# A change to a kernel

A Trainium2 kernel in raw Bass. Each change is traced through the code before it is run; then its result is given, and at the end why.

## The inputs

From the reference program:

~~~python
D_MODEL = 1024
BATCH = 1
SEQ = 1024
DEPTH = 2
CHUNK = 64
SSD_HEADS = 16
SSD_HEAD_DIM = 64
SSD_INNER = SSD_HEADS * SSD_HEAD_DIM
SSD_GROUPS = 2
SSD_STATE = 128
SSD_CONV = 4
SSD_CHUNK = CHUNK
SSD_CONV_DIM = SSD_INNER + 2 * SSD_GROUPS * SSD_STATE
SGU_BLOCK = 128
SGU_GROUPS = 8
SGU_WIDTH = 1024
SGU_GROUP_DIM = SGU_WIDTH // SGU_GROUPS
EVEN_IN = SSD_INNER + SSD_CONV_DIM + SSD_HEADS + 2 * SGU_WIDTH
EVEN_MIX = SSD_INNER + SGU_WIDTH
DIFF_HEADS = 8
DIFF_HEAD_DIM = 64
DIFF_V_DIM = 2 * DIFF_HEAD_DIM
DIFF_QK = DIFF_HEADS * 2 * DIFF_HEAD_DIM
Q_BLOCK = 128
D_FF = 4 * D_MODEL
DEEPNORM_ALPHA = (2 * DEPTH) ** 0.25
DEEPNORM_BETA = (8 * DEPTH) ** -0.25
N_EVEN = (DEPTH + 1) // 2
N_ODD = DEPTH // 2
LN_EPS = 1e-5
kernel_name = 'hybrid_ssd_sgu_diffattn_deepnorm'
~~~

The reference program's inputs, by name, type and shape:

~~~text
x: float32 [1, 1024, 1024]
even_w_in: float32 [1, 1024, 4624]
even_conv_w: float32 [1, 4, 1536]
even_conv_b: float32 [1, 1536]
even_dt_bias: float32 [1, 16]
even_a_log: float32 [1, 16]
even_d: float32 [1, 16]
even_ssd_norm_w: float32 [1, 1024]
even_sgu_ln_g: float32 [1, 1024]
even_sgu_ln_b: float32 [1, 1024]
even_sgu_w: float32 [1, 8, 128, 128]
even_sgu_b: float32 [1, 8, 128]
even_w_out: float32 [1, 2048, 1024]
odd_w_qkv: float32 [1, 1024, 3072]
odd_lambda_q1: float32 [1, 64]
odd_lambda_k1: float32 [1, 64]
odd_lambda_q2: float32 [1, 64]
odd_lambda_k2: float32 [1, 64]
odd_subln_w: float32 [1, 128]
odd_w_out: float32 [1, 1024, 1024]
ln_mix_g: float32 [2, 1024]
ln_mix_b: float32 [2, 1024]
ln_ffn_g: float32 [2, 1024]
ln_ffn_b: float32 [2, 1024]
mlp_w_up: float32 [2, 1024, 4096]
mlp_w_down: float32 [2, 4096, 1024]
~~~

## The kernel

This version passes the check below. Parts that the changes do not touch are left out, as marked.

~~~python
import math
from contextlib import ExitStack, contextmanager
import concourse.bass as bass
from concourse import mybir
F32 = mybir.dt.float32
F32R = mybir.dt.float32r
ALU = mybir.AluOpType
ACT = mybir.ActivationFunctionType
P = 128
D = 1024
SEQ = 1024
KT = D // P
TT = SEQ // P
HALF = 512
F_FF = 4 * D
HEADS = 16
HPT = 2
GROUPS = 2
TPG = KT // GROUPS
CONV = 4
CHUNK = 64
QK = D
SGU_G = 8
DIFF_H = 8
ALPHA = 4.0 ** 0.25
EPS = 1e-5
# ... lines 27 to 32 stand in the diff
COL_DT = COL_C + GROUPS * P
COL_U = COL_DT + HEADS
COL_V = COL_U + D
N_DT, N_SSD = 0, 1
SSD_TILES = 2 + 2 * TPG
N_SGU = N_SSD + GROUPS * SSD_TILES
N_MLP0 = N_SGU + SGU_G
N_ATT = N_MLP0 + F_FF // P
N_MLP1 = N_ATT + 3 * DIFF_H
N_END = N_MLP1 + F_FF // P
Q_SSD = 0
Q_V = Q_SSD + KT
Q_SGU = Q_V + KT
Q_MLP0 = Q_SGU + SGU_G
Q_ATT = Q_MLP0 + F_FF // P
Q_MLP1 = Q_ATT + DIFF_H
Q_END = Q_MLP1 + F_FF // P
# ... lines 50 to 62 stand in the diff
    def __call__(self, ins):
        ins.then_inc(self.sem, 1)
        self.k += 1
        self.eng.wait_ge(self.sem, self.off + self.k)
    @contextmanager
    def loop(self, times, steps):
        with self.eng.Fori(0, times) as i:
            off, k = self.off, self.k
            if steps:
                self.off = self.off + i * steps
            yield i
            assert self.k - k == steps, (self.k - k, steps)
            self.off, self.k = off, k + steps * times
class Index:
    def __init__(self, at, off=0, half=0):
        self.at, self.off, self.half = at, off, half
    def __add__(self, k):
        return Index(self.at + k, self.off, self.half)
    def count(self, k, per=1):
        return self.off * per + (self.at * per + k)
    @property
    def slot(self):
# ... lines 85 to 94 stand in the diff
        return ctx.enter_context(nc.semaphore(name))
    act_hi = sb("act_hi", [P, KT, SEQ], F32R)
    act_lo = sb("act_lo", [P, KT, SEQ], F32R)
    hid_hi = sb("hid_hi", [P, 2, SEQ], F32R)
    hid_lo = sb("hid_lo", [P, 2, SEQ], F32R)
    wu_raw = sb("wu_raw", [P, 2, KT, P])
    wu_hi = sb("wu_hi", [P, 2, KT, P], F32R)
    wu_lo = sb("wu_lo", [P, 2, KT, P], F32R)
    wd_raw = sb("wd_raw", [P, 2, D])
# ... lines 104 to 111 stand in the diff
    stats = sb("stats", [P, 2, 2, 6])
    moments = sb("moments", [P, 2, 4])
    rms = sb("rms", [P, GROUPS, TT])
# ... lines 115 to 180 stand in the diff
    small_in = sem("small_in")
    consts = sem("consts")
# ... lines 183 to 185 left out
    wu_split = sem("wu_split")
    wd_in = [sem("wd_in0"), sem("wd_in1")]
    wd_rounded = sem("wd_rounded")
    wd_split = sem("wd_split")
    up_done = sem("up_done")
    up_free = sem("up_free")
    dn_done = sem("dn_done")
    dn_free = sem("dn_free")
    hid_rounded = sem("hid_rounded")
    hid_ready = sem("hid_ready")
# ... lines 196 to 210 left out
    hid_rounded_att = sem("hid_rounded_att")
# ... lines 212 to 252 left out
    qkv_rounded = sem("qkv_rounded")
    vt_done = sem("vt_done")
# ... lines 255 to 260 stand in the diff
    attn_ready = sem("attn_ready")
    pt_done = sem("pt_done")
    pt_rounded = sem("pt_rounded")
    pt_ready = sem("pt_ready")
    o_done = sem("o_done")
# ... lines 266 to 271 stand in the diff
    w_qkv, w_out1 = t["odd_w_qkv"][0], t["odd_w_out"][0]
    x_tok = t["x"][0].rearrange("(t p) d -> p t d", p=P)
# ... lines 274 to 276 left out
    def eight(ps):
        return ps[:, :].rearrange("p (k n) -> p k n", k=KT)
# ... lines 279 to 286 left out
    def ln_load(eng, number, gname, bname, l):
        eng.wait_ge(ln_done, TT * number)
        eng.dma_start(gam[:, :], t[gname][l].partition_broadcast(P)).then_inc(ln_in, 16)
        eng.dma_start(bet[:, :], t[bname][l].partition_broadcast(P)).then_inc(ln_in, 16)
    def wait_piece(eng, p):
        if p % 4 == 3:
# ... lines 293 to 298 stand in the diff
        def load(n, w, col):
            if n.at >= 2:
                sp_.wait_ge(wu_split, n.count(-1))
            sp_.dma_start(wu_raw[:, n.slot], w.rearrange("(k p) n -> p k n", p=P)[:, :, bass.ds(col, P)]
                          ).then_inc(wu_in[n.slot], 16)
        for i in range(4):
            sp_.dma_start(big[:, 2 * i:2 * i + 2, :], x_tok[:, 2 * i:2 * i + 2, :]).then_inc(x_in[i], 16)
# ... lines 306 to 327 left out
    def _(pool):
        def strip(q, w, row):
            if q.at >= 2:
                pool.wait_ge(wd_split, q.count(-1))
            pool.dma_start(wd_raw[:, q.slot], w[bass.ds(row, P), :]).then_inc(wd_in[q.slot], 16)
# ... lines 333 to 371 left out
        with pool.Fori(0, SGU_G // 2) as i:
            for u in range(2):
# ... lines 374 to 376 left out
                pool.dma_start(bs[0:1, :], t["even_sgu_b"][0][bass.ds(g, 1), :]).then_inc(g_in, 16)
                nc.gpsimd.tensor_copy(v_g[:, :, :], big[:, :, bass.ds(g * P, P)]).then_inc(vg_ready, 1)
                strip(Index(Q_SGU + u, i * 2, i), w_out0, i * 2 * P + (D + u * P))
                pool.wait_ge(mix_done, g + 1)
        ln_load(pool, 1, "ln_mix_g", "ln_mix_b", 0)
        mlp_strips(pool, strip, 0, Q_MLP0)
# ... lines 383 to 392 stand in the diff
    @block.tensor
    def _(pe):
        mm = nc.tensor.matmul
        def three(ps, hi, lo, mhi, mlo, start, stop):
            mm(ps, hi, mhi, start=start, stop=False)
            mm(ps, hi, mlo, start=False, stop=False)
            return mm(ps, lo, mhi, start=False, stop=stop)
        def up(n):
            pe.wait_ge(wu_split, n.count(1))
            for b in range(2):
                if n.at >= 2:
                    pe.wait_ge(up_free, n.count(b - 3, 2))
                for k in range(KT):
                    cut = slice(b * HALF, (b + 1) * HALF)
                    last = three(up_ps[n.slot][:, cut], wu_hi[:, n.slot, k, :], wu_lo[:, n.slot, k, :],
                                 act_hi[:, k, cut], act_lo[:, k, cut], k == 0, k == KT - 1)
                last.then_inc(up_done, 1)
        def down(d, width, q, h):
            pe.wait_ge(wd_split, q.count(width))
            for s in range(TT):
                if 8 * d.at + s >= 2:
                    pe.wait_ge(dn_free, d.count(s - 1, TT))
                for c in range(width):
                    if s == 0:
                        pe.wait_ge(hid_ready, h.count(c + 1))
                    w, row, tok = (q + c).slot, (c if width == 2 else q.slot), slice(s * P, (s + 1) * P)
                    for st, mv in ((hid_hi, wd_hi), (hid_hi, wd_lo), (hid_lo, wd_hi)):
                        for b in range(2):
                            cut = slice(b * HALF, (b + 1) * HALF)
                            last = mm(dn_ps[s % 2][:, cut], st[:, row, tok], mv[:, w, cut],
                                      start=(c == 0 and (st, mv) == (hid_hi, wd_hi)),
                                      stop=(c == width - 1 and st is hid_lo))
                last.then_inc(dn_done, 1)
# ... lines 426 to 540 left out
        with pe.Fori(0, SGU_G // 2) as i:
            for u in range(2):
# ... lines 543 to 549 left out
                nc.tensor.transpose(dn_ps[0][:, 0:P], ws[:, :], ident[:, :]).then_inc(ws_t, 1)
                for b in range(2):
                    mm(dn_ps[1][:, b * HALF:(b + 1) * HALF].rearrange("p (c t) -> p c t", t=P), ones[0:1, :],
                       bs[0:1, :].unsqueeze(1).broadcast_to([1, HALF // P, P]), start=True, stop=False,
                       skip_group_check=True)
                pe.wait_ge(ws_ready, g.count(1))
                pe.wait_ge(vg_ready, g.count(1))
                for b in range(TT):
                    last = mm(dn_ps[1][:, b * P:(b + 1) * P], v_g[:, b, :], wsT[:, :], start=False, stop=True,
                              skip_group_check=True)
                last.then_inc(mix_done, 1)
            down(Index(D_SGU, i), 2, Index(Q_SGU, i * 2, i), Index(KT, i * 2))
        def mlp(n0, q0, d0):
            with pe.Fori(0, F_FF // P // 2) as i:
                for u in range(2):
                    up(Index(n0 + u, i * 2, i))
                down(Index(d0, i), 2, Index(q0, i * 2, i), Index(q0 - KT, i * 2))
# ... lines 567 to 613 stand in the diff
    def _(act):
        fn = nc.scalar.activation
        def round_up_weights(n):
            act.wait_ge(wu_in[n.slot], n.filled())
            if n.at >= 2:
                act.wait_ge(up_done, n.count(-2, 2))
            fn(wu_hi[:, n.slot], wu_raw[:, n.slot], ACT.Copy).then_inc(wu_rounded, 1)
        def round_strip(q):
            act.wait_ge(wd_in[q.slot], q.filled())
            fn(wd_hi[:, q.slot], wd_raw[:, q.slot], ACT.Copy).then_inc(wd_rounded, 1)
# ... lines 624 to 733 left out
        with act.Fori(0, SGU_G // 2) as i:
            for u in range(2):
# ... lines 736 to 738 left out
                act.wait_ge(dn_done, Index(D_SGU, i).count(0, TT))
                round_strip(Index(Q_SGU + u, i * 2, i))
                act.wait_ge(hid_ready, h.count(0))
                for b in range(2):
                    act.wait_ge(up_done, n.count(b + 1, 2))
                    fn(u_t[:, b * HALF:(b + 1) * HALF], up_ps[n.slot][:, b * HALF:(b + 1) * HALF], ACT.Gelu
                       ).then_inc(up_free, 1)
                act.wait_ge(uy_ready, Index(u, i * 2).count(1))
                fn(hid_hi[:, u, :], u_t[:, :], ACT.Copy).then_inc(hid_rounded, 1)
        def mlp(n0, q0, d0, l):
            def turn(i, last):
                for u in range(2):
                    n = Index(n0 + u, i * 2, i)
                    h = Index(q0 - KT + u, i * 2)
                    tile = Index(l * (F_FF // P) + u, i * 2)
                    if not (last and u):
                        round_up_weights(n + 1)
                    act.wait_ge(dn_done, Index(d0, i).count(0, TT))
                    round_strip(Index(q0 + u, i * 2, i))
                    act.wait_ge(hid_ready, h.count(0))
                    for b in range(2):
                        cut = slice(b * HALF, (b + 1) * HALF)
                        act.wait_ge(up_done, n.count(b + 1, 2))
                        fn(relu_h[:, b, :], up_ps[n.slot][:, cut], ACT.Relu).then_inc(up_free, 1)
                        act.wait_ge(up_free, n.count(b + 1, 2))
# ... lines 764 to 769 left out
        def norm(number):
            deviation(number, 0)
            for s in range(TT):
                if s + 1 < TT:
                    deviation(number, s + 1)
                if number < 4:
                    round_act(number, s)
                    fn(acc[:, s, :], acc[:, s, :], ACT.Copy, scale=ALPHA).then_inc(acc_ready, 1)
# ... lines 778 to 813 stand in the diff
    @block.vector
    def _(dve):
        ts, tt, stt = nc.vector.tensor_scalar, nc.vector.tensor_tensor, nc.vector.scalar_tensor_tensor
        step = Chain(dve, dve_step)
        def split_up_weights(n):
            dve.wait_ge(wu_rounded, n.count(1))
            tt(wu_lo[:, n.slot], wu_raw[:, n.slot], wu_hi[:, n.slot], ALU.subtract).then_inc(wu_split, 1)
        def split_strip(q):
            dve.wait_ge(wd_rounded, q.count(1))
            tt(wd_lo[:, q.slot], wd_raw[:, q.slot], wd_hi[:, q.slot], ALU.subtract).then_inc(wd_split, 1)
# ... lines 824 to 827 left out
        def add_down(d, scale=None):
            for s in range(TT):
                dve.wait_ge(dn_done, d.count(s + 1, TT))
                if d.at:
                    dve.wait_ge(dn_free, d.count(s - TT + 1, TT))
                if scale is None:
                    ins = tt(acc[:, s, :], dn_ps[s % 2][:, :], acc[:, s, :], ALU.add)
                else:
                    ins = stt(acc[:, s, :], dn_ps[s % 2][:, :], scale(s), acc[:, s, :], ALU.mult, ALU.add)
                ins.then_inc(dn_free, 1)
        def norm(number, src, gain, bias):
            def variance(s):
                m = moments[:, s % 2]
                for b in range(2):
                    last = nc.vector.bn_stats(stats[:, s % 2, b, :], src[:, s, b * HALF:(b + 1) * HALF])
                step(last)
# ... lines 844 to 850 stand in the diff
            dve.wait_ge(ln_in, 32 * (number + 1))
            for s in range(TT):
# ... lines 853 to 855 left out
                dve.wait_ge(ln_std, TT * number + s + 1)
# ... lines 857 to 1007 left out
        def mlp(n0, q0, d0, l):
# ... lines 1009 to 1025 left out
            turns = F_FF // P // 2
            with dve.Fori(0, turns - l) as i:
                turn(i, False)
            if l:
                turn(turns - 1, True)
        n0_round = {N_MLP0: 1, N_MLP1: 3}
# ... lines 1032 to 1094 stand in the diff
_INS = ['x', 'even_w_in', 'even_conv_w', 'even_conv_b', 'even_dt_bias', 'even_a_log', 'even_d', 'even_ssd_norm_w',
        'even_sgu_ln_g', 'even_sgu_ln_b', 'even_sgu_w', 'even_sgu_b', 'even_w_out', 'odd_w_qkv', 'odd_lambda_q1',
        'odd_lambda_k1', 'odd_lambda_q2', 'odd_lambda_k2', 'odd_subln_w', 'odd_w_out', 'ln_mix_g', 'ln_mix_b',
# ... lines 1098 to 1112 left out
~~~

## The check

Each version is built for the chip and then run in the instruction-level simulator with its race detector on. The run must end, and the outputs must be finite and agree with the reference within bounds. A version can fail by a data race, a semaphore race, a deadlock, NaN or inf, wrong values, a read of memory that it has not written, or a refusal by the build. The simulator fills memory that was never written with NaN and refuses most reads of bytes that still belong to an earlier tile.

## Change 1, to the kernel above

~~~diff
--- before.py
+++ after.py
@@ -27,6 +27,7 @@
 LAMBDA_INIT = 0.8 - 0.6 * math.exp(-0.3)
 SCALE = 64 ** -0.5
 NEG = -1e30
+SHARED = 46400 // 4 + TT * D
 COL_Z, COL_X = 0, D
 COL_B = 2 * D
 COL_C = COL_B + GROUPS * P
@@ -50,13 +51,18 @@
 D_SSD = 0
 D_SGU = D_SSD + KT // 2
 D_MLP0 = D_SGU + SGU_G // 2
-D_ATT = D_MLP0 + F_FF // P // 2
-D_MLP1 = D_ATT + DIFF_H
+D_MLP1 = D_MLP0 + F_FF // P // 2
 D_END = D_MLP1 + F_FF // P // 2
 ROW_CW, ROW_CB, ROW_NW, ROW_SUB = 0, CONV * 12, CONV * 12 + 12, CONV * 12 + 20
 ROWS = ROW_SUB + 1
 SMALL = 11
 DA, ACS, DT, DECAY, CHUNKDECAY = range(5)
+ORDER = [7, 0, 6, 1, 5, 2, 4, 3]
+BLOCKS = TT + 1
+GROUP = ((0, 1, 6, 7), (2, 3, 4, 5))
+UP_AT = {0: (0, 0), 1: (0, 1), 2: (1, 0), 3: (1, 1), 5: (2, 0), 7: (2, 1)}
+UNITS = [(s, b) for gr in GROUP for s in gr for b in range(2)]
+UNITS_AT = {0: (0, 0), 1: (0, 3), 2: (3, 6), 3: (6, 8), 4: (8, 10), 5: (10, 12), 6: (12, 14), 7: (14, 16)}
 class Chain:
     def __init__(self, eng, sem):
         self.eng, self.sem, self.k, self.off = eng, sem, 0, 0
@@ -85,10 +91,10 @@
         return self.at % 2
     def filled(self):
         return self.half * 16 + 16 * (self.at // 2 + 1)
-def build(nc, t, out, upto=99):
+def build(nc, t, out):
     with ExitStack() as ctx:
-        program(nc, ctx, t, out, upto)
-def program(nc, ctx, t, out, upto):
+        program(nc, ctx, t, out)
+def program(nc, ctx, t, out):
     def sb(name, shape, dt=F32, at=None):
         return (at or ctx).enter_context(nc.sbuf_tensor(name, shape, dt))
     def sem(name):
@@ -104,8 +110,6 @@
     wd_hi = sb("wd_hi", [P, 2, D], F32R)
     wd_lo = sb("wd_lo", [P, 2, D], F32R)
     ident = sb("ident", [P, P])
-    upper = sb("upper", [P, P])
-    negmask = sb("negmask", [P, P])
     ones = sb("ones", [P, P])
     feat = sb("feat", [P, ROWS])
     skip = sb("skip", [P, KT])
@@ -115,66 +119,50 @@
     lam = sb("lam", [P, 8])
     cols = sb("cols", [P, 8])
     spare = sb("spare", [P, 1])
-    inv0 = sb("inv0", [P, TT])
+    inv0 = sb("inv0", [P, 2, TT])
     ostat = sb("ostat", [P, 3, TT])
-    big_at = ExitStack()
-    big = sb("big", [P, TT, D], F32, big_at)
-    big_at.close()
-    r1 = ExitStack()
-    q_hi, q_lo = (sb(f"q_{x}", [P, SEQ], F32R, r1) for x in ("hi", "lo"))
-    k_hi, k_lo = (sb(f"k_{x}", [P, SEQ], F32R, r1) for x in ("hi", "lo"))
-    v_hi, v_lo = (sb(f"v_{x}", [P, TT, P], F32R, r1) for x in ("hi", "lo"))
-    pt_hi, pt_lo = (sb(f"pt_{x}", [P, TT, P], F32R, r1) for x in ("hi", "lo"))
-    r1.close()
-    r1 = ExitStack()
-    relu_h = sb("relu_h", [P, 2, HALF], F32, r1)
-    sq_h = sb("sq_h", [P, 2, HALF], F32, r1)
-    gam = sb("gam", [P, D], F32, r1)
-    bet = sb("bet", [P, D], F32, r1)
-    r1.close()
-    keep_r1 = sb("keep_r1", [P, TT, D])
-    r2 = ExitStack()
-    par = sb("par", [P, TT, 5, HEADS], F32, r2)
-    parj = sb("parj", [P, TT, 5, HPT], F32, r2)
-    parf = sb("parf", [P, 8], F32, r2)
-    r2b = ExitStack()
-    cT = sb("cT", [P, SEQ], F32, r2b)
-    b_tok = sb("b_tok", [P, TT, P], F32, r2b)
-    cb = sb("cb", [P, SEQ], F32, r2b)
-    cin = sb("cin", [P, CONV - 1 + SEQ], F32, r2b)
-    xsT = sb("xsT", [P, SEQ], F32, r2b)
-    x_dt = sb("x_dt", [P, TT, P], F32, r2b)
-    x_dec = sb("x_dec", [P, TT, P], F32, r2b)
-    c_dec = sb("c_dec", [P, SEQ], F32, r2b)
-    mt = sb("mt", [P, SEQ], F32, r2b)
-    state = sb("state", [P, TT, P], F32, r2b)
-    r2b.close()
-    rows = sb("rows", [ROWS, P], F32, r2b)
-    d_rows = sb("d_rows", [KT, 2], F32, r2b)
-    d_rep = sb("d_rep", [KT, P], F32, r2b)
-    dtT = sb("dtT", [HEADS, SEQ], F32, r2b)
-    dtb = sb("dtb", [HEADS, 1], F32, r2b)
-    sp = sb("sp", [P, 8, P], F32, r2b)
-    a_row = sb("a_row", [P, HEADS], F32, r2b)
-    lrow = sb("lrow", [P, 4, 64], F32, r2b)
-    r2b.close()
-    r2.close()
+    def share(*tensors, at=None):
+        at = at or ctx
+        return [sb(name, shape, dt, at) for name, shape, dt in tensors]
+    at = ExitStack()
+    big, = share(("big", [P, TT, D], F32), at=at)
+    ssd_at = ExitStack()
+    upper, negmask, par, parj, parf = share(
+        ("upper", [P, P], F32),
+        ("negmask", [P, P], F32),
+        ("par", [P, TT, 5, HEADS], F32), ("parj", [P, TT, 5, HPT], F32), ("parf", [P, 8], F32), at=ssd_at)
+    tmp_at = ExitStack()
+    rows, d_rows, d_rep, dtT, dtb, sp, a_row, lrow = share(
+        ("rows", [ROWS, P], F32), ("d_rows", [KT, 2], F32), ("d_rep", [KT, P], F32), ("dtT", [HEADS, SEQ], F32),
+        ("dtb", [HEADS, 1], F32), ("sp", [P, 6, P], F32), ("a_row", [P, HEADS], F32), ("lrow", [P, 4, 64], F32),
+        at=tmp_at)
+    tmp_at.close()
+    cT, b_tok, cb, cin, xsT, x_dt, x_dec, c_dec, mt, state = share(
+        ("cT", [P, SEQ], F32), ("b_tok", [P, TT, P], F32), ("cb", [P, SEQ], F32), ("cin", [P, CONV - 1 + SEQ], F32),
+        ("xsT", [P, SEQ], F32), ("x_dt", [P, TT, P], F32), ("x_dec", [P, TT, P], F32), ("c_dec", [P, SEQ], F32),
+        ("mt", [P, SEQ], F32), ("state", [P, TT, P], F32), at=tmp_at)
+    tmp_at.close()
+    ssd_at.close()
+    vgam, vbet = share(("vgam", [P, D], F32), ("vbet", [P, D], F32), at=tmp_at)
+    tmp_at.close()
+    u_t, v_g, ws, wsT, bs = share(("u_t", [P, SEQ], F32), ("v_g", [P, TT, P], F32), ("ws", [P, P], F32),
+                                  ("wsT", [P, P], F32), ("bs", [P, P], F32), at=tmp_at)
+    tmp_at.close()
+    at.close()
+    relu_h, sq_h, gam, bet = share(("relu_h", [P, 2, HALF], F32), ("sq_h", [P, 2, HALF], F32),
+                                   ("gam", [P, D], F32), ("bet", [P, D], F32), at=at)
+    at.close()
+    q_hi, q_lo, k_hi, k_lo, v_hi, v_lo, pt_hi, pt_lo = share(
+        *[(f"{x}_{y}", [P, SEQ], F32R) for x in "qk" for y in ("hi", "lo")],
+        *[(f"{x}_{y}", [P, TT, P], F32R) for x in ("v", "pt") for y in ("hi", "lo")], at=at)
+    tab, e01 = share(("tab", [P, SEQ], F32), ("e01", [P, 2, BLOCKS * P], F32), at=at)
+    at.close()
+    sb("shared", [P, SHARED - TT * D])
     acc = sb("acc", [P, TT, D])
-    r3 = ExitStack()
-    vgam = sb("vgam", [P, D], F32, r3)
-    vbet = sb("vbet", [P, D], F32, r3)
-    r3.close()
-    r3 = ExitStack()
-    u_t = sb("u_t", [P, SEQ], F32, r3)
-    v_g = sb("v_g", [P, TT, P], F32, r3)
-    ws = sb("ws", [P, P], F32, r3)
-    wsT = sb("wsT", [P, P], F32, r3)
-    bs = sb("bs", [P, P], F32, r3)
-    r3.close()
-    r3 = ExitStack()
-    tab = sb("tab", [P, SEQ], F32, r3)
-    e01 = sb("e01", [P, 2, SEQ], F32, r3)
-    r3.close()
+    qs = ((q_hi, q_lo), (hid_hi[:, 1, :], hid_lo[:, 1, :]))
+    ks = ((k_hi, k_lo), (wd_hi[:, 1, :], wd_lo[:, 1, :]))
+    vT = wd_raw[:, 1, :]
+    osq = wd_raw[:, 1, 0:HALF]
     up_ps = [ctx.enter_context(nc.psum_tensor(f"up_ps{i}", [P, SEQ], F32)) for i in range(2)]
     dn_ps = [ctx.enter_context(nc.psum_tensor(f"dn_ps{i}", [P, SEQ], F32)) for i in range(2)]
     x_in = [sem(f"x_in{i}") for i in range(4)]
@@ -255,6 +243,12 @@
     vt_rounded = sem("vt_rounded")
     v_ready = sem("v_ready")
     s_done = sem("s_done")
+    ptb_done = sem("ptb_done")
+    ptb_rounded = sem("ptb_rounded")
+    ptb_ready = sem("ptb_ready")
+    o_read = sem("o_read")
+    du_done = sem("du_done")
+    du_free = sem("du_free")
     s_biased = sem("s_biased")
     negmax = sem("negmax")
     e_done = sem("e_done")
@@ -266,6 +260,7 @@
     osq_done = sem("osq_done")
     osum_done = sem("osum_done")
     os_dve = sem("os_dve")
+    os_ready = sem("os_ready")
     os_std = sem("os_std")
     out_sent = sem("out_sent")
     w_in, w_out0 = t["even_w_in"][0], t["even_w_out"][0]
@@ -293,6 +288,16 @@
             eng.wait_ge(v_done, TT * (p // 4 + 1))
         else:
             eng.wait_ge(v_piece, p // 4 * 3 + p % 4 + 1)
+    def ebuf(s):
+        w = (s + 1) * P
+        return slice(0, w) if s >= 4 else slice(BLOCKS * P - w, BLOCKS * P)
+    def four(ps):
+        return ps.rearrange("p (k n) -> p k n", k=4)
+    def hid_group(hid, gr):
+        pairs = hid[:, 0, :].rearrange("p (a n) -> p a n", n=2 * P)
+        return pairs[:, 0:4:3, :] if gr == 0 else pairs[:, 1:3, :]
+    def group_ps(ps, gr):
+        return ps.rearrange("p (a n) -> p a n", n=2 * P)
     block = ctx.enter_context(nc.Block())
     @block.sync
     def _(sp_):
@@ -383,10 +388,14 @@
         nc.gpsimd.iota(tab[:, :], pattern=[[-1, SEQ]], base=SEQ - P, channel_multiplier=1,
                        allow_small_or_imprecise_dtypes=True).then_inc(tab_iota, 1)
         ln_load(pool, 2, "ln_ffn_g", "ln_ffn_b", 0)
+        def att_strip(q, row):
+            pool.wait_ge(wd_split, q.count(0))
+            pool.dma_start(wd_raw[:, 0], w_out1[bass.ds(row, P), :]).then_inc(wd_in[q.slot], 16)
         with pool.Fori(0, DIFF_H // 2) as i:
             for u in range(2):
-                strip(Index(Q_ATT + u, i * 2, i), w_out1, i * 2 * P + u * P)
-        pool.wait_ge(dn_done, TT * D_MLP1)
+                att_strip(Index(Q_ATT + u, i * 2, i), i * 2 * P + u * P)
+        pool.wait_ge(du_done, 2 * TT * DIFF_H)
+        pool.wait_ge(wd_split, Q_MLP1)
         ln_load(pool, 3, "ln_mix_g", "ln_mix_b", 1)
         mlp_strips(pool, strip, 1, Q_MLP1)
         ln_load(pool, 4, "ln_ffn_g", "ln_ffn_b", 1)
@@ -567,47 +576,124 @@
         transposes(acc, 1)
         mlp(N_MLP0, Q_MLP0, D_MLP0)
         transposes(acc, 2)
-        with pe.Fori(0, DIFF_H // 2) as i:
+        pt_ps, o_ps = up_ps[0][:, 0:HALF], up_ps[0][:, HALF:SEQ]
+        fill_ps, unit_ps = up_ps[1][:, 0:HALF], up_ps[1][:, HALF:SEQ]
+        def up_half(n, b):
+            if b == 0:
+                pe.wait_ge(wu_split, n.count(1))
+            pe.wait_ge(up_free, n.count(b, 2))
+            for k in range(KT):
+                last = three(fill_ps, wu_hi[:, n.slot, k, :], wu_lo[:, n.slot, k, :],
+                             act_hi[:, k, b * HALF:(b + 1) * HALF], act_lo[:, k, b * HALF:(b + 1) * HALF],
+                             k == 0, k == KT - 1)
+            last.then_inc(up_done, 1)
+        def scores(parity, k):
+            s = ORDER[k]
+            width = (s + 1) * P
+            (qh, ql), (kh, kl) = qs[parity], ks[parity]
+            for m in range(2):
+                d = slice(m * 64, (m + 1) * 64)
+                for at in range(0, width, HALF):
+                    cut = slice(at, min(at + HALF, width))
+                    last = three(dn_ps[m][:, cut], qh[d, s * P:(s + 1) * P], ql[d, s * P:(s + 1) * P],
+                                 kh[d, cut], kl[d, cut], True, True)
+            last.then_inc(s_done, 1)
+        def units(H, at, to):
+            for x in range(at, to):
+                s, b = UNITS[x]
+                pe.wait_ge(du_free, H.count(x, 2 * TT)) if H.at or x else None
+                for st, mv in ((hid_hi, wd_hi), (hid_hi, wd_lo), (hid_lo, wd_hi)):
+                    last = mm(unit_ps, st[:, 0, s * P:(s + 1) * P], mv[:, 0, b * HALF:(b + 1) * HALF],
+                              start=(mv is wd_hi and st is hid_hi), stop=(st is hid_lo))
+                last.then_inc(du_done, 1)
+        def sums_of_squares(H, gr):
+            pe.wait_ge(osq_done, H.count(gr + 1, 2))
+            for c in range(4):
+                last = mm(unit_ps[:, c:c + 1], osq[:, c * P:(c + 1) * P], ones[:, 0:1], start=True, stop=True,
+                          skip_group_check=True)
+            last.then_inc(osum_done, 1)
+        def head(H, parity, n, down, more):
+            prev = H + -1
+            for k in range(TT):
+                s = ORDER[k]
+                K = k
+                if k < TT - 1 or more:
+                    pe.wait_ge(s_biased, H.count(K + 1, TT))
+                    if k == TT - 1:
+                        pe.wait_ge(up_free, n.count(4, 2))
+                        scores(1 - parity, 0)
+                    else:
+                        scores(parity, k + 1)
+                if k == 0:
+                    pe.wait_ge(up_free, n.count(0, 2))
+                    if down:
+                        pe.wait_ge(du_free, prev.count(0, 2 * TT)) if prev.at else None
+                    for c in range(TT):
+                        last = nc.tensor.transpose(up_ps[1][:, c * P:(c + 1) * P], vT[:, c * P:(c + 1) * P],
+                                                   ident[:, :])
+                    last.then_inc(vt_done, 1)
+                pe.wait_ge(attn_ready, H.count(K + 1, TT))
+                e = e01[:, 0, ebuf(s)]
+                for c in range(min(s + 1, 4)):
+                    last = nc.tensor.transpose(pt_ps[:, c * P:(c + 1) * P], e[:, c * P:(c + 1) * P], ident[:, :])
+                last.then_inc(pt_done, 1)
+                if k == 0:
+                    pe.wait_ge(v_ready, H.count(1))
+                    if down:
+                        sums_of_squares(prev, 1)
+                at, to = UNITS_AT[k] if down else (0, 0)
+                if k == 1 and down:
+                    pe.wait_ge(os_dve, prev.count(2, 2))
+                    pe.wait_ge(o_read, prev.count(2, 2))
+                    pe.wait_ge(wd_split, Index(Q_ATT - 1, H.off).count(H.at))
+                if k == 4:
+                    if down:
+                        pe.wait_ge(du_free, prev.count(8, 2 * TT))
+                    sums_of_squares(H, 0)
+                    if down:
+                        pe.wait_ge(os_dve, H.count(1, 2))
+                units(prev, at, min(at + 1, to))
+                if more and k in UP_AT:
+                    c, b = UP_AT[k]
+                    up_half(n + c, b)
+                if s >= 4:
+                    pe.wait_ge(pt_ready, H.count(K + 1, TT))
+                    for c in range(4, s + 1):
+                        last = nc.tensor.transpose(pt_ps[:, (c - 4) * P:(c - 3) * P], e[:, c * P:(c + 1) * P],
+                                                   ident[:, :])
+                    last.then_inc(ptb_done, 1)
+                units(prev, at + 1, min(at + 2, to))
+                if s < 4:
+                    pe.wait_ge(pt_ready, H.count(K + 1, TT))
+                if k == 4:
+                    pe.wait_ge(o_read, H.count(1, 2))
+                if k == 0 and down:
+                    pe.wait_ge(o_read, prev.count(2, 2))
+                col = GROUP[k // 4].index(s) * P
+                for c in range(s + 1):
+                    if c == 4:
+                        pe.wait_ge(ptb_ready, H.count(k // 2 + 1, 4))
+                    last = three(o_ps[:, col:col + P], v_hi[:, c, :], v_lo[:, c, :], pt_hi[:, c, :], pt_lo[:, c, :],
+                                 c == 0, c == s)
+                if k % 4 == 3:
+                    last.then_inc(o_done, 1)
+                units(prev, at + 2, to)
+        for c in range(3):
+            for b in range(2):
+                up_half(Index(N_ATT + c), b)
+        pe.wait_ge(up_free, 2 * N_ATT + 4)
+        scores(0, 0)
+        head(Index(0), 0, Index(N_ATT + 3), False, True)
+        with pe.Fori(0, DIFF_H // 2 - 1) as i:
             for u in range(2):
-                H = Index(u, i * 2)
-                for c in range(3):
-                    up(Index(N_ATT + 3 * u + c, i * 6, i * 3))
-                pe.wait_ge(up_free, Index(N_ATT + 3 * u + 2, i * 6, i * 3).count(2, 2))
-                pe.wait_ge(dn_free, Index(D_ATT + u, i * 2).count(0, TT))
-                for c in range(TT):
-                    last = nc.tensor.transpose(dn_ps[0][:, c * P:(c + 1) * P], e01[:, 0, c * P:(c + 1) * P], ident[:, :])
-                last.then_inc(vt_done, 1)
-                def scores(s):
-                    width = (s + 1) * P
-                    for m in range(2):
-                        d = slice(m * 64, (m + 1) * 64)
-                        for at in range(0, width, HALF):
-                            cut = slice(at, min(at + HALF, width))
-                            last = three(dn_ps[m][:, cut], q_hi[d, s * P:(s + 1) * P], q_lo[d, s * P:(s + 1) * P],
-                                         k_hi[d, cut], k_lo[d, cut], True, True)
-                    last.then_inc(s_done, 1)
-                pe.wait_ge(v_ready, H.count(1))
-                for s in range(TT):
-                    if s:
-                        pe.wait_ge(s_biased, H.count(s, TT))
-                    scores(s)
-                    pe.wait_ge(attn_ready, H.count(s + 1, TT))
-                    for c in range(s + 1):
-                        last = nc.tensor.transpose(up_ps[0][:, c * P:(c + 1) * P], e01[:, 0, c * P:(c + 1) * P],
-                                                   ident[:, :])
-                    last.then_inc(pt_done, 1)
-                    pe.wait_ge(pt_ready, H.count(s + 1, TT))
-                    for c in range(s + 1):
-                        last = three(up_ps[1][:, s * P:(s + 1) * P], v_hi[:, c, :], v_lo[:, c, :], pt_hi[:, c, :],
-                                     pt_lo[:, c, :], c == 0, c == s)
-                last.then_inc(o_done, 1)
-                pe.wait_ge(osq_done, H.count(1))
-                for s in range(TT):
-                    last = mm(up_ps[0][:, s:s + 1], e01[:, 0, s * P:(s + 1) * P], ones[:, 0:1], start=True, stop=True,
-                              skip_group_check=True)
-                last.then_inc(osum_done, 1)
-                pe.wait_ge(os_dve, H.count(1))
-                down(Index(D_ATT + u, i * 2), 1, Index(Q_ATT + u, i * 2, i), Index(Q_ATT - KT + u, i * 2))
+                head(Index(1 + u, i * 2), 1 - u, Index(N_ATT + 6 + 3 * u, i * 6, i * 3), True, True)
+        head(Index(DIFF_H - 1), 1, Index(N_MLP1), True, False)
+        last_head = Index(DIFF_H - 1)
+        pe.wait_ge(du_free, last_head.count(0, 2 * TT))
+        sums_of_squares(last_head, 1)
+        pe.wait_ge(os_dve, last_head.count(2, 2))
+        pe.wait_ge(wd_split, Q_MLP1)
+        units(last_head, 0, 2 * TT)
         transposes(acc, 3)
         mlp(N_MLP1, Q_MLP1, D_MLP1)
     @block.scalar
@@ -778,36 +864,76 @@
         norm(1)
         mlp(N_MLP0, Q_MLP0, D_MLP0, 0)
         norm(2)
-        with act.Fori(0, DIFF_H // 2) as i:
+        pt_ps, o_ps = up_ps[0][:, 0:HALF], up_ps[0][:, HALF:SEQ]
+        fill_ps = up_ps[1][:, 0:HALF]
+        def half_out(n, c, b, parity):
+            if c < 2:
+                act.wait_ge(up_done, (n + c).count(b + 1, 2))
+                fn((qs, ks)[c][parity][0][:, b * HALF:(b + 1) * HALF], fill_ps, ACT.Copy).then_inc(qkv_rounded, 1)
+        def weights(H, k, parity):
+            act.wait_ge(negmax, H.count(k + 1, TT))
+            for m in range(2):
+                e = e01[:, m, ebuf(ORDER[k])]
+                last = fn(e, e, ACT.Exp, bias=cols[:, 2 + m:3 + m], scale=SCALE, accum_out=cols[:, 4 + m:5 + m])
+            last.then_inc(e_done, 1)
+        def group_out(H, gr):
+            act.wait_ge(o_done, H.count(gr + 1, 2))
+            fn(osq, o_ps, ACT.Square).then_inc(osq_done, 1)
+            fn(hid_group(hid_hi, gr), group_ps(o_ps, gr), ACT.Copy, scale=feat[:, ROW_SUB:ROW_SUB + 1]
+               ).then_inc(hid_rounded_att, 1)
+        def deviations(H):
+            act.wait_ge(os_ready, H.count(1))
+            fn(ostat[:, 1, :], ostat[:, 1, :], ACT.Sqrt).then_inc(os_std, 1)
+        def head(H, parity, n, down, more, filled):
+            prev = H + -1
+            for k in range(TT):
+                if k and more and k - 1 in UP_AT:
+                    half_out(n, *UP_AT[k - 1], 1 - parity)
+                if k == 0:
+                    act.wait_ge(vt_done, H.count(1))
+                    fn(v_hi[:, :, :], eight(up_ps[1]), ACT.Copy).then_inc(vt_rounded, 1)
+                    if down:
+                        group_out(prev, 1)
+                if k == 4:
+                    group_out(H, 0)
+                act.wait_ge(pt_done, H.count(k + 1, TT))
+                w = min(ORDER[k] + 1, 4)
+                fn(pt_hi[:, 0:w, :], four(pt_ps)[:, 0:w, :], ACT.Copy).then_inc(pt_rounded, 1)
+                if k < TT - 1:
+                    weights(H, k + 1, parity)
+                elif more:
+                    weights(H + 1, 0, 1 - parity)
+                if k == 0 and down:
+                    deviations(prev)
+                    if prev.at:
+                        act.wait_ge(du_done, prev.count(0, 2 * TT))
+                    round_att_strip(prev)
+                if ORDER[k] >= 4:
+                    act.wait_ge(ptb_done, H.count(k // 2 + 1, 4))
+                    w = ORDER[k] + 1
+                    fn(pt_hi[:, 4:w, :], four(pt_ps)[:, 0:w - 4, :], ACT.Copy).then_inc(ptb_rounded, 1)
+                if more and k in UP_AT and UP_AT[k][1] == 0:
+                    round_up_weights(n + (UP_AT[k][0] + 1))
+        def round_att_strip(H):
+            q = Index(Q_ATT + H.at, H.off, H.half)
+            act.wait_ge(wd_in[q.slot], q.filled())
+            fn(wd_hi[:, 0], wd_raw[:, 0], ACT.Copy).then_inc(wd_rounded, 1)
+        for c in range(3):
+            n = Index(N_ATT)
+            round_up_weights(n + (c + 1))
+            for b in range(2):
+                half_out(n, c, b, 0)
+        weights(Index(0), 0, 0)
+        head(Index(0), 0, Index(N_ATT + 3), False, True, False)
+        with act.Fori(0, DIFF_H // 2 - 1) as i:
             for u in range(2):
-                H = Index(u, i * 2)
-                for c in range(3):
-                    n = Index(N_ATT + 3 * u + c, i * 6, i * 3)
-                    round_up_weights(n + 1)
-                    if c == 0:
-                        act.wait_ge(dn_done, Index(D_ATT + u - 1, i * 2).count(0, TT))
-                        round_strip(Index(Q_ATT + u, i * 2, i))
-                    if c < 2:
-                        for b in range(2):
-                            cut = slice(b * HALF, (b + 1) * HALF)
-                            act.wait_ge(up_done, n.count(b + 1, 2))
-                            fn((q_hi, k_hi)[c][:, cut], up_ps[n.slot][:, cut], ACT.Copy).then_inc(qkv_rounded, 1)
-                act.wait_ge(vt_done, H.count(1))
-                fn(v_hi[:, :, :], eight(dn_ps[0]), ACT.Copy).then_inc(vt_rounded, 1)
-                for s in range(TT):
-                    act.wait_ge(negmax, H.count(s + 1, TT))
-                    for m in range(2):
-                        e = e01[:, m, 0:(s + 1) * P]
-                        last = fn(e, e, ACT.Exp, bias=cols[:, 2 + m:3 + m], scale=SCALE, accum_out=cols[:, 4 + m:5 + m])
-                    last.then_inc(e_done, 1)
-                    act.wait_ge(pt_done, H.count(s + 1, TT))
-                    fn(pt_hi[:, 0:s + 1, :], eight(up_ps[0])[:, 0:s + 1, :], ACT.Copy).then_inc(pt_rounded, 1)
-                act.wait_ge(o_done, H.count(1))
-                fn(e01[:, 0, :], up_ps[1][:, :], ACT.Square).then_inc(osq_done, 1)
-                fn(hid_hi[:, u, :], up_ps[1][:, :], ACT.Copy, scale=feat[:, ROW_SUB:ROW_SUB + 1]
-                   ).then_inc(hid_rounded_att, 1)
-                act.wait_ge(os_dve, H.count(1))
-                fn(ostat[:, 1, :], ostat[:, 1, :], ACT.Sqrt).then_inc(os_std, 1)
+                head(Index(1 + u, i * 2, i), 1 - u, Index(N_ATT + 6 + 3 * u, i * 6, i * 3), True, True, True)
+        last_head = Index(DIFF_H - 1)
+        head(last_head, 1, Index(N_MLP1), True, False, True)
+        group_out(last_head, 1)
+        deviations(last_head)
+        act.wait_ge(du_done, last_head.count(0, 2 * TT))
+        round_att_strip(last_head)
         norm(3)
         mlp(N_MLP1, Q_MLP1, D_MLP1, 1)
         norm(4)
@@ -844,7 +970,8 @@
                 step(nc.vector.bn_aggr(m[:, 0:2], stats[:, s % 2].rearrange("p b c -> p (b c)")))
                 ts(m[:, 2:3], m[:, 1:2], EPS, None, ALU.add).then_inc(ln_var, 1)
             if number:
-                dve.wait_ge(dn_free, TT * (0, D_MLP0, D_ATT, D_MLP1, D_END)[number])
+                dve.wait_ge(*{1: (dn_free, TT * D_MLP0), 2: (dn_free, TT * D_MLP1), 3: (du_free, 2 * TT * DIFF_H),
+                               4: (dn_free, TT * D_END)}[number])
             else:
                 dve.wait_ge(v_evac, 2 * TT)
             variance(0)
@@ -1032,63 +1159,126 @@
         mlp(N_MLP0, Q_MLP0, D_MLP0, 0)
         norm(2, acc, gam, bet)
         dve.wait_ge(tab_iota, 1)
-        step(ts(e01[:, 0, :], tab[:, :], -0.5 / SCALE, None, ALU.mult))
-        step(stt(tab[:, :], tab[:, :], 0.5 / SCALE, e01[:, 0, :], ALU.mult, ALU.min))
+        step(ts(e01[:, 0, 0:SEQ], tab[:, :], -0.5 / SCALE, None, ALU.mult))
+        step(stt(tab[:, :], tab[:, :], 0.5 / SCALE, e01[:, 0, 0:SEQ], ALU.mult, ALU.min))
         step(nc.vector.memset(tab[0:64, SEQ - 64:SEQ], NEG))
+        pt_ps, o_ps = up_ps[0][:, 0:HALF], up_ps[0][:, HALF:SEQ]
+        fill_ps, unit_ps = up_ps[1][:, 0:HALF], up_ps[1][:, HALF:SEQ]
+        def half_out(n, H, c, b, parity):
+            cut = slice(b * HALF, (b + 1) * HALF)
+            if c < 2:
+                hi, lo = (qs, ks)[c][parity]
+                dve.wait_ge(qkv_rounded, H.count(2 * c + b + 1, 4))
+                tt(lo[:, cut], fill_ps, hi[:, cut], ALU.subtract).then_inc(up_free, 1)
+            else:
+                dve.wait_ge(up_done, (n + c).count(b + 1, 2))
+                nc.vector.tensor_copy(vT[:, cut], fill_ps).then_inc(up_free, 1)
+        def biased(H, k):
+            w = (ORDER[k] + 1) * P
+            dve.wait_ge(s_done, H.count(k + 1, TT))
+            nc.vector.memset(spare[:, :], 0.0)
+            for m in range(2):
+                last = nc.vector.tensor_tensor_reduce(e01[:, m, ebuf(ORDER[k])], dn_ps[m][:, 0:w], tab[:, SEQ - w:SEQ],
+                                                      1.0, -3e38, ALU.add, ALU.max, cols[:, m:m + 1])
+            last.then_inc(s_biased, 1)
+            dve.wait_ge(s_biased, H.count(k + 1, TT))
+            ts(cols[:, 2:4], cols[:, 0:2], -SCALE, None, ALU.mult).then_inc(negmax, 1)
+        def combine(H, k, parity):
+            s = ORDER[k]
+            dve.wait_ge(e_done, H.count(k + 1, TT))
+            nc.vector.reciprocal(inv0[:, parity, s:s + 1], cols[:, 4:5])
+            step(nc.vector.reciprocal(cols[:, 6:7], cols[:, 5:6]))
+            step(stt(cols[:, 7:8], cols[:, 4:5], lam[:, 3:4], cols[:, 6:7], ALU.mult, ALU.mult))
+            stt(e01[:, 0, ebuf(s)], e01[:, 1, ebuf(s)], cols[:, 7:8], e01[:, 0, ebuf(s)], ALU.mult, ALU.add
+                ).then_inc(attn_ready, 1)
+        def group_lo(H, gr):
+            dve.wait_ge(hid_rounded_att, H.count(gr + 1, 2))
+            stt(hid_group(hid_lo, gr), group_ps(o_ps, gr), feat[:, ROW_SUB:ROW_SUB + 1], hid_group(hid_hi, gr),
+                ALU.mult, ALU.subtract).then_inc(o_read, 1)
+        def group_sums(H, gr, parity):
+            at = 4 * gr
+            dve.wait_ge(osum_done, H.count(gr + 1, 2))
+            for lo in range(2):
+                g2 = GROUP[gr][2 * lo]
+                step(tt(ostat[:, 0, g2:g2 + 2], unit_ps[:, 2 * lo:2 * lo + 2], inv0[:, parity, g2:g2 + 2], ALU.mult))
+                last = tt(ostat[:, 0, g2:g2 + 2], ostat[:, 0, g2:g2 + 2], inv0[:, parity, g2:g2 + 2], ALU.mult)
+            last.then_inc(os_dve, 1)
+        def factors(H, parity):
+            dve.wait_ge(os_dve, H.count(2, 2))
+            ts(ostat[:, 1, :], ostat[:, 0, :], 1.0 / P, EPS, ALU.mult, ALU.add).then_inc(os_ready, 1)
+            dve.wait_ge(os_std, H.count(1))
+            step(nc.vector.reciprocal(ostat[:, 1, :], ostat[:, 1, :]))
+            step(stt(ostat[:, 2, :], ostat[:, 1, :], 1.0 - LAMBDA_INIT, inv0[:, parity, :], ALU.mult, ALU.mult))
+        def units(H, at, to):
+            for x in range(at, to):
+                s, b = UNITS[x]
+                cut = slice(b * HALF, (b + 1) * HALF)
+                dve.wait_ge(du_done, H.count(x + 1, 2 * TT))
+                if H.at:
+                    dve.wait_ge(du_free, (H + -1).count(x + 1, 2 * TT))
+                stt(acc[:, s, cut], unit_ps, ostat[:, 2, s:s + 1], acc[:, s, cut], ALU.mult, ALU.add
+                    ).then_inc(du_free, 1)
+        def split_att_strip(H):
+            dve.wait_ge(wd_rounded, Index(Q_ATT + H.at, H.off).count(1))
+            tt(wd_lo[:, 0], wd_raw[:, 0], wd_hi[:, 0], ALU.subtract).then_inc(wd_split, 1)
+        def head(H, parity, n, down, more, filled):
+            prev = H + -1
+            for k in range(TT):
+                if k == 0 and filled:
+                    half_out(n + -3, H, 2, 1, parity)
+                combine(H, k, parity)
+                if k and more and k - 1 in UP_AT:
+                    half_out(n, H + 1, *UP_AT[k - 1], 1 - parity)
+                if k == 0:
+                    dve.wait_ge(vt_rounded, H.count(1))
+                    tt(v_lo[:, :, :], eight(up_ps[1]), v_hi[:, :, :], ALU.subtract).then_inc(v_ready, 1)
+                if k < TT - 1:
+                    biased(H, k + 1)
+                elif more:
+                    step(ts(tab[:, :], tab[:, :], 0.5, None, ALU.mult))
+                    dve.wait_ge(pt_done, H.count(TT, TT))
+                    biased(H + 1, 0)
+                if k == 0 and down:
+                    group_lo(prev, 1)
+                if k == 4:
+                    group_lo(H, 0)
+                dve.wait_ge(pt_rounded, H.count(k + 1, TT))
+                w = min(ORDER[k] + 1, 4)
+                tt(pt_lo[:, 0:w, :], four(pt_ps)[:, 0:w, :], pt_hi[:, 0:w, :], ALU.subtract).then_inc(pt_ready, 1)
+                if k == 0 and down:
+                    group_sums(prev, 1, 1 - parity)
+                    factors(prev, 1 - parity)
+                    split_att_strip(prev)
+                if k == 4:
+                    group_sums(H, 0, parity)
+                at, to = UNITS_AT[k] if down else (0, 0)
+                units(prev, at, min(at + 1, to))
+                if ORDER[k] >= 4:
+                    dve.wait_ge(ptb_rounded, H.count(k // 2 + 1, 4))
+                    w = ORDER[k] + 1
+                    tt(pt_lo[:, 4:w, :], four(pt_ps)[:, 0:w - 4, :], pt_hi[:, 4:w, :], ALU.subtract
+                       ).then_inc(ptb_ready, 1)
+                units(prev, at + 1, to)
+                if more and k in UP_AT and UP_AT[k][1] == 0:
+                    split_up_weights(n + (UP_AT[k][0] + 1))
+        for c in range(3):
+            n = Index(N_ATT)
+            split_up_weights(n + (c + 1))
+            for b in range(2):
+                half_out(n, Index(0), c, b, 0)
+        biased(Index(0), 0)
         dve.wait_ge(acc_ready, 3 * TT)
-        with step.loop(DIFF_H // 2, 2 * (2 * TT + 4)) as i:
+        head(Index(0), 0, Index(N_ATT + 3), False, True, False)
+        with step.loop(DIFF_H // 2 - 1, 46) as i:
             for u in range(2):
-                H = Index(u, i * 2)
-                split_n = Index(N_ATT + 3 * u, i * 6, i * 3)
-                for c in range(3):
-                    split_up_weights(split_n + (c + 1))
-                    if c == 0:
-                        split_strip(Index(Q_ATT + u, i * 2, i))
-                    ps = up_ps[(split_n + c).slot]
-                    for b in range(2):
-                        cut = slice(b * HALF, (b + 1) * HALF)
-                        if c < 2:
-                            dve.wait_ge(qkv_rounded, H.count(2 * c + b + 1, 4))
-                            tt((q_lo, k_lo)[c][:, cut], ps[:, cut], (q_hi, k_hi)[c][:, cut], ALU.subtract
-                               ).then_inc(up_free, 1)
-                        else:
-                            dve.wait_ge(up_done, (split_n + c).count(b + 1, 2))
-                            nc.vector.tensor_copy(e01[:, 0, cut], ps[:, cut]).then_inc(up_free, 1)
-                dve.wait_ge(vt_rounded, H.count(1))
-                tt(v_lo[:, :, :], eight(dn_ps[0]), v_hi[:, :, :], ALU.subtract).then_inc(v_ready, 1)
-                for s in range(TT):
-                    w = (s + 1) * P
-                    if s:
-                        dve.wait_ge(pt_done, H.count(s, TT))
-                    dve.wait_ge(s_done, H.count(s + 1, TT))
-                    nc.vector.memset(spare[:, :], 0.0)
-                    for m in range(2):
-                        last = nc.vector.tensor_tensor_reduce(e01[:, m, 0:w], dn_ps[m][:, 0:w], tab[:, SEQ - w:SEQ], 1.0,
-                                                              -3e38, ALU.add, ALU.max, cols[:, m:m + 1])
-                    last.then_inc(s_biased, 1)
-                    dve.wait_ge(s_biased, H.count(s + 1, TT))
-                    ts(cols[:, 2:4], cols[:, 0:2], -SCALE, None, ALU.mult).then_inc(negmax, 1)
-                    dve.wait_ge(e_done, H.count(s + 1, TT))
-                    nc.vector.reciprocal(inv0[:, s:s + 1], cols[:, 4:5])
-                    step(nc.vector.reciprocal(cols[:, 6:7], cols[:, 5:6]))
-                    step(stt(cols[:, 7:8], cols[:, 4:5], lam[:, 3:4], cols[:, 6:7], ALU.mult, ALU.mult))
-                    stt(e01[:, 0, 0:w], e01[:, 1, 0:w], cols[:, 7:8], e01[:, 0, 0:w], ALU.mult, ALU.add
-                        ).then_inc(attn_ready, 1)
-                    dve.wait_ge(pt_rounded, H.count(s + 1, TT))
-                    tt(pt_lo[:, 0:s + 1, :], eight(up_ps[0])[:, 0:s + 1, :], pt_hi[:, 0:s + 1, :], ALU.subtract
-                       ).then_inc(pt_ready, 1)
-                ts(tab[:, :], tab[:, :], 0.5, None, ALU.mult)
-                dve.wait_ge(hid_rounded_att, H.count(1))
-                stt(hid_lo[:, u, :], up_ps[1][:, :], feat[:, ROW_SUB:ROW_SUB + 1], hid_hi[:, u, :],
-                    ALU.mult, ALU.subtract).then_inc(hid_ready, 1)
-                dve.wait_ge(osum_done, H.count(1))
-                step(tt(ostat[:, 0, :], up_ps[0][:, 0:TT], inv0[:, :], ALU.mult))
-                step(tt(ostat[:, 1, :], ostat[:, 0, :], inv0[:, :], ALU.mult))
-                ts(ostat[:, 1, :], ostat[:, 1, :], 1.0 / P, EPS, ALU.mult, ALU.add).then_inc(os_dve, 1)
-                dve.wait_ge(os_std, H.count(1))
-                step(nc.vector.reciprocal(ostat[:, 1, :], ostat[:, 1, :]))
-                step(stt(ostat[:, 2, :], ostat[:, 1, :], 1.0 - LAMBDA_INIT, inv0[:, :], ALU.mult, ALU.mult))
-                add_down(Index(D_ATT + u, i * 2), lambda s: ostat[:, 2, s:s + 1])
+                head(Index(1 + u, i * 2), 1 - u, Index(N_ATT + 6 + 3 * u, i * 6, i * 3), True, True, True)
+        last_head = Index(DIFF_H - 1)
+        head(last_head, 1, Index(N_MLP1), True, False, True)
+        group_lo(last_head, 1)
+        group_sums(last_head, 1, 1)
+        factors(last_head, 1)
+        split_att_strip(last_head)
+        units(last_head, 0, 2 * TT)
         norm(3, acc, gam, bet)
         mlp(N_MLP1, Q_MLP1, D_MLP1, 1)
         norm(4, acc, gam, bet)
~~~

### Trace

1. The diff, in order.
 - Constants: `SHARED`; `D_ATT` removed, so `D_MLP1` follows `D_MLP0`; tables `ORDER`, `GROUP`, `UP_AT`, `UNITS`, `UNITS_AT`.
 - `build`/`program`: `upto` dropped.
 - SBUF: `upper` and `negmask` move into the shared area, `inv0` doubles, `sp` shrinks, `acc` moves behind a 46400-byte `shared`, and `qs`, `ks`, `vT`, `osq` alias hid/wd rows.
 - New semaphores `ptb_*`, `o_read`, `du_done`, `du_free`, `os_ready`; helpers `ebuf`, `four`, `hid_group`, `group_ps`.
 - Pool: `att_strip` uses only slot 0 of `wd_raw`; new waits stand before `ln_load` 3.
 - PE, ACT and DVE: attention is rewritten as a pipelined `head`, with the down projection in units through `unit_ps`.
 - DVE `norm`: start waits change.

2. Space. Wide tensors: act 65536, hid 16384, wu 24576, wd 24576, together 131072 bytes. Small ones: `ident` and `ones` 1024, `feat` 276, `skip` 32, `stats` 96, `moments` 32, `rms` 64, `lam` 32, `cols` 32, `spare` 4, `inv0` 64, `ostat` 96, together 1752. Shared 46400 plus `acc` 32768 is 79168. The total is 211992. The Trainium skill's SBUF page leaves about 208 KiB, so about 800 bytes remain, and rounding the few small tensors up to 32 bytes costs less.

3. Does an attention buffer reach `acc`? Eight tensors of 4096 make 32768; `tab` 4096; `e01` 2*9*128*4 = 9216. The sum is 46080, below 46400. The SSD set is 32768 + 3936 + 40972 = 77676, inside the area plus `acc`. Its overlap with `acc` starts within `cb`; the old layout also laid `acc` over the SSD set. `vgam` now lies over `upper`, `negmask` and `par`; the waits on its load are in left-out lines, so this stays undecided.

4. Does `ebuf` let two row tiles collide? `ORDER` alternates 7,0,6,1,5,2,4,3. Tile 7 takes columns 0:1024 and tile 0 takes 1024:1152. Tile 6 takes 0:896 and tile 1 takes 896:1152. Tile 4 takes 0:640 and tile 3 takes 640:1152. Neighbours are disjoint. Tile 6 overwrites tile 7 only after DVE waited `pt_rounded` for k=0 and `ptb_rounded` for k=0, so both transposes are over. At the turn to the next head, tile 3 against tile 7 is guarded by `pt_done` at `H.count(TT, TT)`.

5. PSUM. `pt_ps` and `o_ps` are the two banks of `up_ps[0]`, `fill_ps` and `unit_ps` those of `up_ps[1]`. The v transpose fills all of `up_ps[1]` at k=0. It waits `up_free` up to the current n and `du_free` for the previous head's units. The first unit or sum after it sits behind `v_ready`, which DVE raises after its read. That place is ordered.

6. `UP_AT` for n: k=0,1 give tile n, k=2,3 give n+1, k=5,7 give n+2. The (2,1) half is copied out by the next head's `half_out(n + -3, H, 2, 1, parity)` before `combine`. PE waits for it through `up_free` `n.count(0, 2)` ahead of the v transpose, so `vT` is complete. Head 7 has `more` false and `filled` true, which fits.

7. `step.loop(DIFF_H // 2 - 1, 46)`: per head, `combine` has 2 steps times 8, `group_sums` 2 times 2, `factors` 2, `tab` 1, in all 23. Two heads give 46, so the assertion holds.

8. The single strip buffer. Pool's `att_strip` waits `wd_split` `q.count(0)`, so `wd_raw[:, 0]` is reloaded only after the earlier split. ACT overwrites `wd_hi[:, 0]` only after `du_done` for the earlier head's 16 units. Strip counts still rise by one per head: 56 to 64. PE waits for the new strip before unit 0 at k=1, then at the end waits `wd_split` for 64. Closed.

9. `hid` row 0: group 0 of head H is written after `o_done`, incremented at k=3. Units 0 to 7 of the previous head were issued by then, since `UNITS_AT[3]` is (6, 8), and PE matmuls complete in program order by the skill's tensor page. Group 1 is written in the next head after units 8 to 15. No overwrite is left open.

10. Counters that cross the attention phase. `dn_done` and `dn_free`: attention no longer touches them, and `D_MLP1` equals `D_MLP0` + 16, so they agree. `up_done`, `up_free` and `wu_*` keep three tiles per head. `wd_in`, `wd_rounded` and `wd_split` keep one per head. The remaining one is `hid_ready`.

11. Who raised `hid_ready` in attention? The removed line was `ALU.mult, ALU.subtract).then_inc(hid_ready, 1)`, once per head. Its replacement in `group_lo` ends `.then_inc(o_read, 1)`. No added line increments `hid_ready`.

12. Does the reader still count those eight? The values are Q_SGU = 16, Q_MLP0 = 24, Q_ATT = 56, Q_MLP1 = 64. `down(Index(D_SGU, i), 2, ..., Index(KT, i * 2))` starts from 8, after the eight SSD tiles. The first MLP uses `Index(q0 - KT, ...)` = 16 and ends at 48. The old attention used `Q_ATT - KT` = 48 to 56. The second MLP, unchanged, uses q0 - KT = 56.

13. First trip of the second `mlp` on ACT: `h = Index(q0 - KT + u, i * 2)` with u=0, i=0 gives at = 56, and `act.wait_ge(hid_ready, h.count(0))` needs 56. The semaphore stands at 48. That wait is ahead of `fn(relu_h..., ACT.Relu)`, so ACT produces no hidden tile. PE's `down` waits `hid_ready` at 57. The DVE body of `mlp` is left out, but it is unaltered, and the accounting of step 12 makes it give one increment per tile, each needing ACT's output. Nothing else can supply the missing eight.

14. Could that DVE body raise `hid_ready` ahead of ACT? A ready hidden tile requires `hid_hi` from ACT, so no. PE, ACT and then DVE stop for ever, and the output is never finished.

15. Weighing. Attention traced clean in the places tested; the unseen `vgam` load is only a possibility. The short `hid_ready` count is certain on every schedule, at the first turn of the last MLP. The forecast is a hang there.

Verdict before the run: it deadlocks (chance of passing: 4 in 100).

### Result

The version deadlocked.

~~~text
DeadlockException: Deadlock detected!
simulate(): machine quiescent with 6 timeline(s) still parked — deadlock:
  Core 0: ACT waits for DVE, DVE waits for ACT.
  The program has branches, so an instruction said to be still to come may never run.
  Core 0: ACT is stuck at I-6483 (RegisterAlu, just before kernel.py:848): hid_ready (Sem120) is 48 and must be >= 56. DVE I-9048 (TensorTensor, kernel.py:1150) would add 1, but comes 8 instructions after I-9034, where DVE is stuck; 3 more instructions would add to it.
  Core 0: DVE is stuck at I-9034 (TensorTensor, kernel.py:1147): up_free (Sem116) is 170 and must be >= 171. ACT I-6485 (Activation, kernel.py:848) would add 1, but comes 1 instruction after I-6483, where ACT is stuck; 7 more instructions would add to it.
  Core 0: SP is stuck at I-9335 (FusedRegOps, just before kernel.py:307): wu_split (Sem110) is 87 and must be >= 88. DVE I-9024 (TensorTensor, kernel.py:946) adds 1 on each pass of its loop, and DVE is stuck in that loop at I-9034; 2 more instructions would add to it.
  Core 0: PE is stuck at I-9368 (FusedRegOps, just before kernel.py:431): wd_split (Sem114) is 65 and must be >= 66. DVE I-9028 (TensorTensor, kernel.py:949) adds 1 on each pass of its loop, and DVE is stuck in that loop at I-9034; 3 more instructions would add to it.
  Core 0: PL is stuck at I-9349 (FusedRegOps, just before kernel.py:337): wd_split (Sem114) is 65 and must be >= 66. DVE I-9028 (TensorTensor, kernel.py:949) adds 1 on each pass of its loop, and DVE is stuck in that loop at I-9034; 3 more instructions would add to it.
~~~

## Trying a fix

Steps 11 to 13 found this fault: ACT's line has `hid_ready` at 48 against 56, and DVE lacks ACT's `up_free` 171. A repair must supply one increment per head. `group_sums` can, after `group_lo`, on an unsignalled instruction, leaving every later count unchanged.

~~~diff
--- before.py
+++ after.py
@@ -1203,4 +1203,6 @@
                 step(tt(ostat[:, 0, g2:g2 + 2], unit_ps[:, 2 * lo:2 * lo + 2], inv0[:, parity, g2:g2 + 2], ALU.mult))
                 last = tt(ostat[:, 0, g2:g2 + 2], ostat[:, 0, g2:g2 + 2], inv0[:, parity, g2:g2 + 2], ALU.mult)
+                if gr == 1 and lo == 0:
+                    last.then_inc(hid_ready, 1)
             last.then_inc(os_dve, 1)
         def factors(H, parity):
~~~

`group_sums` runs with gr 1 once in each of heads 1 to 7 and once after the last, so `hid_ready` rises from 48 to 56 on DVE, as before the change. The step total of 46 and the memory stay as they are, and the instruction chosen carries no other increment. The remaining risk is a wrong value in the rewritten attention that the deadlock hid; the hand-over to the last MLP looks ordered by `du_free` and `acc_ready`. Chance of passing: 85 in 100.

The patched version passed the check.

The run confirms that nothing else the check looks for was hidden behind the deadlock; the patched version was not run on a chip. The patch cures the fault, adds no wait and takes back no part of the change. "A repair must supply one increment per head" is too strong: taking eight off the base `q0 - KT` in PE's `down` call and ACT's `h`, for the second MLP only, would also fit the printed lines.

## Why change 1 failed

A semaphore wait never ends when its count is above the total of the increments that can run without it; the code and the message give this rule. Before the change the borrowed base was right only because attention advanced the hidden tiles and the strips together. The Trainium skill's page on debugging hangs lists unsatisfiable semaphore waits as a cause, so a chip would hang too (not run).

The trace in hindsight. The forecast before the first run was right; steps 11 to 13 decided it. Step 5 is false in "`du_free` for the previous head's units": `prev.count(0, 2 * TT)` is 16 times the number of the previous head, the units of heads up to H-2, and the wait is skipped where `prev.at` is 0, at heads 1, 3 and 5. At heads 3 and 5 the order comes from `up_free`, whose last increment DVE makes in `half_out(n + -3, H, 2, 1, parity)`, after it has read the units of head H-2; head 1 has no earlier units. Step 8 is false in "PE waits for the new strip before unit 0 at k=1": for head 1 the wait is 55 + 1 = 56, already met, while the strip makes 57. The ordering comes from `attn_ready` at k=1, on which PE waits before unit 0 and which DVE raises after `split_att_strip`; the patched version leaves those lines alone. Step 8 is also too broad in "ACT overwrites `wd_hi[:, 0]` only after `du_done`": `if prev.at:` skips that wait at heads 3 and 5, where ACT's earlier wait on `vt_done` stands in for it, since PE issues that transpose after the older units. Step 13's wait at 57 was never reached in the failing run, as PE parked at `wd_split` 66. So in step 14's "PE, ACT and then DVE" PE belongs last: it waited on DVE, which waited on ACT. Steps 12 to 14 leaned on the left-out DVE body. Step 3's doubt over `vgam` drew no report from the run of the patched version, which keeps that layout.

To carry over. When a rewrite drops one stage's increment or moves it to another semaphore, total the old semaphore's increments up to each later absolute wait, above all where the wait's base is borrowed from a different counter, as `q0 - KT` was.
